# A change to a kernel

A Trainium2 kernel in raw Bass. Each change is traced through the code before it is run; then its result is given, and at the end why.

## The inputs

From the reference program:

~~~python
D_MODEL = 1024
BATCH = 1
SEQ = 1024
DEPTH = 1
D_MIX = 2 * D_MODEL
D_SSM = D_MIX // 2
SSM_HEAD_DIM = 64
SSM_HEADS = D_SSM // SSM_HEAD_DIM
SSM_GROUPS = 2
SSM_HEADS_PER_GROUP = SSM_HEADS // SSM_GROUPS
D_STATE = 128
D_CONV = 5
CHUNK = 128
D_XBC = D_SSM + 2 * SSM_GROUPS * D_STATE
D_ATTN = D_MIX - D_SSM
ATTN_HEADS = 8
ATTN_HEAD_DIM = D_ATTN // ATTN_HEADS // 2
ATTN_V_DIM = 2 * ATTN_HEAD_DIM
Q_BLOCK = 128
D_IN_PROJ = D_SSM + D_XBC + 2 * SSM_HEADS + 4 * D_ATTN
ALPHA = (2.0 * DEPTH) ** 0.25
BETA = (8.0 * DEPTH) ** -0.25
LN_EPS = 1e-5
RMS_EPS = 1e-5
_first_inputs = first_inputs
_narrow_inputs = first_inputs
CHUNK_2 = 64
D_MIX_2 = D_MODEL
HEAD_DIM = 64
GROUP_W = D_MIX_2 // 4
A_GROUPS = GROUP_W // HEAD_DIM
A_BLOCK = 128
B_HEADS = GROUP_W // HEAD_DIM
B_PREV_CHUNKS = 8
B_BAND = (B_PREV_CHUNKS + 1) * CHUNK_2
REL_CLIP = 128
C_HEADS = GROUP_W // HEAD_DIM
IDX_HEADS = 8
IDX_DIM = 64
TOPK_MAX = 256
T5_BUCKETS = 32
T5_MAX_DIST = 128
N_MEM = 256
def setup_inputs(seed=0):
    out = dict(first_inputs(seed))
    for name, value in second_inputs(seed + 1).items():
        if name != "x":
            out[name + "_2"] = value
    for name, value in third_inputs(seed + 2).items():
        if name != "x":
            out[name + "_3"] = value
    return out
def setup_inputs(seed=0):
    import zlib
    import numpy as np
    out = dict(_drawn_inputs(seed))
    spreads = {}
    factors = {'sinks_3': 2.82, 'norm_mlp_g_3': 2.714}
    for name, (base, spread) in spreads.items():
        noise = np.random.default_rng([zlib.crc32(name.encode()), seed]).standard_normal(out[name].shape)
        drawn = base * np.exp(spread * noise) if base else spread * noise
        out[name] = __import__('jax').numpy.asarray(drawn.astype(out[name].dtype))
    for name, factor in factors.items():
        out[name] = (out[name] * factor).astype(out[name].dtype)
    return out
~~~

## The kernel

This version passes the check below. Parts that the changes do not touch are left out, as marked.

~~~python
import math
from contextlib import ExitStack
import concourse.bass as bass
from concourse import mybir
P = 128
D = 1024
S = 1024
ST = S // P
KT = D // P
F32 = mybir.dt.float32
F32R = mybir.dt.float32r
ALU = mybir.AluOpType
# ... lines 13 to 37 left out
def shape_constants(np):
    eye = np.eye(P, dtype=np.float32)
# ... lines 40 to 57 left out
S_LEN = S
# ... lines 59 to 76 left out
    def at(self, name, n):
        return self[name], n + (TAKEN_OVER[name][1] if name in TAKEN_OVER else 0)
# ... lines 79 to 85 left out
    def __init__(self, S, name, lanes, order=()):
        self.sems, self.values, self.n = [S[f"{name}{i}"] for i in range(lanes)], [0] * lanes, 0
        self.order = list(order)
        self.at = {x: (self.sems[i % lanes], 16 * (i // lanes + 1)) for i, x in enumerate(self.order)}
    def start(self, e, name, out, in_):
        lane = self.n % len(self.sems)
        if self.values[lane]:
            e.wait_ge(self.sems[lane], self.values[lane])
        e.dma_start(out, in_).then_inc(self.sems[lane], 16)
        self.n, self.values[lane] = self.n + 1, self.values[lane] + 16
        if self.order:
            assert self.order[self.n - 1] == name, (self.order[self.n - 1], name)
        self.at[name] = (self.sems[lane], self.values[lane])
    def __getitem__(self, name):
        return self.at[name]
class Space:
    def __init__(self, nc, prefix, start, end):
        self.nc, self.prefix, self.at, self.end = nc, prefix, start, end
    def take(self, name, shape, dtype=F32):
        n = 4
        for k in shape[1:]:
            n *= k
        t = self.nc.alloc_sbuf_tensor_at(f"{self.prefix}_{name}", shape, dtype, offset=self.at)
        self.at += (n + 31) // 32 * 32
        assert self.at <= self.end, (self.prefix, name, self.at, self.end)
        return t[tuple(slice(None) for _ in shape)]
    def several(self, name, count, shape, dtype=F32):
        return [self.take(f"{name}{i}", shape, dtype) for i in range(count)]
# ... lines 114 to 124 left out
def columns(w, c0, n):
    return w[:, c0:c0 + n].rearrange("(k p) n -> p k n", p=P)
def products(pe, out, pairs):
    for i, (lhsT, rhs) in enumerate(pairs):
        last = pe.matmul(out, lhsT, rhs, start=i == 0, stop=i == len(pairs) - 1)
    return last
def natural(pe, out, xT, st, w, c0, n, more=()):
    return products(pe, out, [(xT[:, k, st * P:(st + 1) * P], w[:, k, c0:c0 + n]) for k in range(KT)] + list(more))
def flipped(pe, out, xT, s0, n, w, c0, m):
    return products(pe, out, [(w[:, k, c0:c0 + m], xT[:, k, s0:s0 + n]) for k in range(KT)])
def flipped_pair(pe, pair, xT, w, c0, m=P):
    for half in range(2):
        last = flipped(pe, pair[0:m, half * 512:(half + 1) * 512], xT, half * 512, 512, w, c0, m)
    return last
def transposed(pe, bank, blocks, eye):
    for i, b in enumerate(blocks):
        n = b.shape[0]
        last = pe.transpose(bank[:, i * P:i * P + n], b, eye[0:n, 0:n])
    return last
def parts_products(pe, out, pairs):
    n, i = 3 * len(pairs), 0
    for lhsT, rhs in pairs:
        for x, y in ((lhsT[0], rhs[0]), (lhsT[0], rhs[1]), (lhsT[1], rhs[0])):
            last = pe.matmul(out, x, y, start=i == 0, stop=i == n - 1)
            i += 1
    return last
# ... lines 151 to 179 left out
    sp, S, L, dr, m = K.sp, K.S, K.loads, K.dr, K.p1
# ... lines 181 to 191 left out
    for st in range(1, 3):
# ... lines 193 to 198 left out
    for st in range(3, ST):
# ... lines 200 to 208 left out
    a, S, m = K.a, K.S, K.p1
# ... lines 210 to 214 left out
    v, S, m = K.v, K.S, K.p1
    v.wait_ge(S["nw_hi"], item + 1)
    v.tensor_tensor(m.wlo[item % 4], m.stage[item % 2], m.whi[item % 4], ALU.subtract).then_inc(S["nw_lo"], 1)
def dve_norm(K):
    v, S, m = K.v, K.S, K.p1
# ... lines 220 to 225 left out
    def turned_lo(st):
        v.wait_ge(S["ln_hi"], st + 1)
        cols = slice(st * P, (st + 1) * P)
# ... lines 229 to 238 left out
    for st in range(ST):
# ... lines 240 to 258 left out
        w, st = n // ST, n % ST
        if st in (2, 4) and w + 1 < len(NAT) and 2 * (w + 1) + (st == 4) >= 4:
# ... lines 261 to 264 left out
    a, S, m = K.a, K.S, K.p1
# ... lines 266 to 273 left out
    for st in range(ST):
        a.wait_ge(S["ln_turned"], st + 1)
        a.activation(K.hThi[:, :, st * P:(st + 1) * P], by_k(K.pair[3]), ACT.Copy).then_inc(S["ln_hi"], 1)
        if st in (1, 2):
# ... lines 278 to 281 left out
        w, st = n // ST, n % ST
# ... lines 283 to 287 left out
def pe_norm(K):
    pe, S, m = K.pe, K.S, K.p1
    pe.wait_ge(*K.loads["eye"])
    def job(n):
        w, st = n // ST, n % ST
# ... lines 293 to 298 left out
        cols = slice(st * P, (st + 1) * P)
# ... lines 300 to 304 left out
    for st in range(ST):
# ... lines 306 to 316 left out
    g, S, m = K.g, K.S, K.p1
    g.wait_ge(S["half"], 1)
    def saved(n):
        w, half = NAT[n // ST]
# ... lines 321 to 324 left out
    for st in range(ST):
# ... lines 326 to 340 left out
    for st in range(ST - 3, ST):
# ... lines 342 to 368 left out
def item_quarter(K, n, pair, q):
    half, ks = q // 2, range(4 * (q % 2), 4 * (q % 2) + 4)
    ss = slice(half * 512, (half + 1) * 512)
# ... lines 372 to 379 left out
    sp, S, L, dr, m = K.sp, K.S, K.loads, K.dr, K.p2
# ... lines 381 to 398 left out
    pe, S, m = K.pe, K.S, K.p2
# ... lines 400 to 443 left out
    a, S, m = K.a, K.S, K.p2
# ... lines 445 to 495 left out
def dve_conv(K):
    v, S, vs, m = K.v, K.S, K.vs, K.p2
# ... lines 498 to 504 left out
    for raw in m.raw:
# ... lines 506 to 531 left out
    for r in range(12):
# ... lines 533 to 544 left out
        raw, acc = m.raw[r % 2], m.acc[r % 3]
# ... lines 546 to 568 left out
    g, S, m = K.g, K.S, K.p2
# ... lines 570 to 587 left out
        at = []
# ... lines 589 to 597 left out
    pe, S = K.pe, K.S
# ... lines 599 to 606 left out
        last = item_quarter(K, n, K.pair[0], q)
# ... lines 608 to 610 left out
    a, S, qk = K.a, K.S, K.p3.qk
# ... lines 612 to 620 left out
def dve_quarters(K, ks):
    v, S = K.v, K.S
    for k in ks:
        x = k // 2
        if k % 2:
# ... lines 626 to 628 left out
            hi, lo = K.p3.qk[x % 3]
# ... lines 630 to 635 left out
def sp_scan(K):
    sp, S, L, m = K.sp, K.S, K.loads, K.p3
# ... lines 638 to 658 left out
    def parts(x):
        cols = slice(x % 2 * 512, (x % 2 + 1) * 512)
        sp.wait_ge(S["qk_lo"], x + 1)
        for part in range(2):
# ... lines 663 to 685 left out
    pe, S, m = K.pe, K.S, K.p3
# ... lines 687 to 689 left out
        last = pe.matmul(K.pair[3][:, k * P:(k + 1) * P], m.y[c % 2][:, k * P:(k + 1) * P], m.diag[k // 4], start=True, stop=True)
    last.then_inc(S["sc_m"], 1)
def pe_scan(K):
    pe, S, m = K.pe, K.S, K.p3
# ... lines 694 to 731 left out
        for half in range(2):
# ... lines 733 to 779 left out
    a, S, m = K.a, K.S, K.p3
# ... lines 781 to 784 left out
        for part, (table, mask) in enumerate(((K.dtA_hi, K.upper), (K.dtA_lo, K.upper), (K.dtA_hi, K.lower))):
# ... lines 786 to 835 left out
    g, S, m = K.g, K.S, K.p3
# ... lines 837 to 888 left out
    v, S, lq = K.v, K.S, K.p4.lq
# ... lines 890 to 900 left out
    v, S, vs, m = K.v, K.S, K.vs, K.p3
# ... lines 902 to 938 left out
        half = slice(gr * 512, (gr + 1) * 512)
# ... lines 940 to 1017 left out
    S = K.S
# ... lines 1019 to 1022 left out
    for part in range(2):
        e.wait_ge(*K.loads[("qk_out", HALVES - 1, part)])
UNITS = A_HEADS * ST
def sp_att(K):
    sp, S, L, dr, m = K.sp, K.S, K.loads, K.dr, K.p4
# ... lines 1028 to 1045 left out
        for part in range(2):
# ... lines 1047 to 1049 left out
    for half in range(2):
        cols = slice(half * 512, (half + 1) * 512)
# ... lines 1052 to 1060 left out
def pe_att(K):
    pe, S, m = K.pe, K.S, K.p4
    pe.wait_ge(S["sc_exp"], 2 * ST)
    for r in range(UNITS + 5):
        if r < UNITS:
# ... lines 1066 to 1073 left out
            for i in range(2):
# ... lines 1075 to 1078 left out
                for half in range(2):
                    cols = slice(half * 512, (half + 1) * 512)
# ... lines 1081 to 1110 left out
    a, S, m = K.a, K.S, K.p4
# ... lines 1112 to 1139 left out
    v, S, vs, m = K.v, K.S, K.vs, K.p4
# ... lines 1141 to 1188 left out
    g, S, m = K.g, K.S, K.p4
# ... lines 1190 to 1202 left out
    S = K.S
    e.wait_ge(S["att_y"], UNITS)
    e.wait_ge(S["att_yc"], UNITS)
    for half in range(14, 16):
# ... lines 1207 to 1209 left out
    sp, S, L, m = K.sp, K.S, K.loads, K.p5
# ... lines 1211 to 1218 left out
        for st in range(4 * sh, 4 * sh + 4):
# ... lines 1220 to 1222 left out
    a, S, m = K.a, K.S, K.p5
# ... lines 1224 to 1239 left out
        last = a.activation(m.whi[g % 2], m.wstage[g % 2], ACT.Copy)
# ... lines 1241 to 1244 left out
    v, S, m = K.v, K.S, K.p5
# ... lines 1246 to 1255 left out
        last = v.tensor_tensor(m.wlo[g % 2], m.wstage[g % 2], m.whi[g % 2], ALU.subtract)
# ... lines 1257 to 1260 left out
    sp, S, L, m = K.sp, K.S, K.loads, K.p5
# ... lines 1262 to 1264 left out
    for st in range(4):
# ... lines 1266 to 1271 left out
    for st in range(4, ST):
# ... lines 1273 to 1279 left out
    pe, S, m = K.pe, K.S, K.p5
# ... lines 1281 to 1299 left out
    for n, kind in TAIL1:
# ... lines 1301 to 1318 left out
    a, S, m = K.a, K.S, K.p5
# ... lines 1320 to 1324 left out
    for n, kind in TAIL1:
# ... lines 1326 to 1340 left out
    g, S, m = K.g, K.S, K.p5
    att_over(K, g)
    for st in range(ST):
# ... lines 1344 to 1349 left out
def dve_out1(K):
    v, S, vs, m = K.v, K.S, K.vs, K.p5
# ... lines 1352 to 1355 left out
        v.scalar_tensor_tensor(r, r, ALPHA, K.pair[st % 4], ALU.mult, ALU.add).then_inc(S["pj_res"], 1)
    def first(st):
# ... lines 1358 to 1367 left out
    def second(st):
# ... lines 1369 to 1396 left out
    def low(st):
        cols = slice(st * P, (st + 1) * P)
        v.wait_ge(S["pj_hT"], st + 1)
        v.tensor_tensor(K.h2lo[:, :, cols], by_k(turn_pair(K, st)), K.h2hi[:, :, cols], ALU.subtract).then_inc(S["pj_hlo"], 1)
# ... lines 1401 to 1403 left out
    for st in range(4, ST):
        residual(st)
    for st in range(4):
# ... lines 1407 to 1423 left out
def project_one_over(K, e):
    e.wait_ge(K.S["pj_hT"], ST)
    e.wait_ge(K.S["pj_hlo"], ST)
    e.wait_ge(K.S["pj_h2"], ST)
    for st in range(4, ST):
        e.wait_ge(*K.stores[("b1p", st)])
K_ORDER = (0, 1, 2, 3, 6, 7, 4, 5)
EARLY_K = 6
# ... lines 1432 to 1436 left out
def act_part_y(K, q, out):
    a, S, o = K.a, K.S, K.project["b2p"]
    src, hi, _ = part_y(K, q, out)
    if q == 0 and not out:
        a.wait_ge(S["at_sc"], ALL_UNITS)
    if q >= 2:
        a.wait_ge(S["pj_mm"], o.n0 + 2 * q - 2)
    if out:
        a.wait_ge(S["at_gate"], A_UNITS // 2 + 2 * (q + 1))
    else:
        for i in range(2):
            a.wait_ge(*K.loads[("b2p", "y", q, i)])
    a.activation(hi, src, ACT.Copy).then_inc(S["py_hi"], 1)
def dve_part_y(K, q, out):
    v, S = K.v, K.S
    src, hi, lo = part_y(K, q, out)
    v.wait_ge(*S.at("py_hi", 2 * q + out + 1))
    v.tensor_tensor(lo, src, hi, ALU.subtract).then_inc(S["py_lo"], 1)
def act_part_w(K, c):
    a, S, o = K.a, K.S, K.project["b2p"]
    ks = slice(K_ORDER[2 * c], K_ORDER[2 * c] + 2)
    for half in range(2):
        if c == 0:
            a.wait_ge(*K.loads[("b2p", "w", half)])
        a.activation(o.whi[half][:, ks], o.w[half][:, ks], ACT.Copy).then_inc(S["pw_hi"], 1)
def dve_part_w(K, c):
    v, S, o = K.v, K.S, K.project["b2p"]
    ks = slice(K_ORDER[2 * c], K_ORDER[2 * c] + 2)
    for half in range(2):
        v.wait_ge(*S.at("pw_hi", 2 * c + half + 1))
        v.tensor_tensor(o.wlo[half][:, ks], o.w[half][:, ks], o.whi[half][:, ks], ALU.subtract).then_inc(S["pw_lo"], 1)
def sp_quarter(K, q):
    o = K.project["b2p"]
    cols = slice(q * 2 * P, (q + 1) * 2 * P)
    for i, (k0, k1) in enumerate(((0, 4), (6, 8))):
# ... lines 1472 to 1474 left out
        K.loads.start(K.sp, ("b2p", "y", q, i), o.y[q][:, 4 * i:4 * i + k1 - k0], o.yT_dram[k0:k1, :, cols].rearrange("k p s -> p k s"))
def sp_project(K, p):
    sp, S, L, o = K.sp, K.S, K.loads, K.project[p]
    attend_over(K, sp)
    for q in (2, 3):
# ... lines 1480 to 1485 stand in the diff
        L.start(sp, (p, "h", st), o.h[st % 2], o.h_dram[st * P:(st + 1) * P, :])
    sp.wait_ge(S["pj_mm"], o.n0 + ST)
    for name, tile, src in o.ahead:
        L.start(sp, name, tile, src)
def pe_project(K, p):
    pe, S, o = K.pe, K.S, K.project[p]
    for r in range(ST + 2):
        st = r - 2
        if st >= 0:
            if st == 0:
                pe.wait_ge(S["at_gate"], ALL_UNITS // 4)
            if st >= 2:
# ... lines 1498 to 1503 stand in the diff
                pe.wait_ge(S["pj_res"], o.n0 + r - 1)
            elif r == 0:
                pe.wait_ge(S["at_shift"], ALL_UNITS)
            for c in range(KT // 2):
# ... lines 1508 to 1511 left out
                for half in range(2):
                    for j in (2 * c, 2 * c + 1):
                        hi = o.yhi[q % 2][:, j, cols]
                        lo = o.out_lo[:, j - EARLY_K, r * P:(r + 1) * P] if out else o.ylo[q][:, j, cols]
# ... lines 1516 to 1519 left out
def dve_project(K, p):
    v, S, vs, o = K.v, K.S, K.vs, K.project[p]
# ... lines 1522 to 1524 left out
    for r in range(ST + 1):
# ... lines 1526 to 1528 left out
        st = r - 1
        if st >= 0:
# ... lines 1531 to 1535 left out
            v.wait_ge(S["pj_std"], o.n0 + st + 1)
            norm_scale(K, v, s, x, x, o.g, o.b).then_inc(S["pj_r"], 1)
            v.wait_ge(S["pj_r"], o.n0 + st + 1)
            h2, s = o.h2[st % 2], K.stat[(2 * st + 1) % 12]
            if st >= 2:
                v.wait_ge(S["pj_turned"], o.n0 + st - 1)
# ... lines 1542 to 1544 left out
            if o.b2 is not None:
# ... lines 1546 to 1548 left out
                v.wait_ge(S["pj_std2"], o.n0 + st + 1)
                norm_scale(K, v, s, h2, x, o.g2, o.b2).then_inc(S["pj_h2"], 1)
            else:
                square_stats(K, v, s, h2, x, RMS3_EPS).then_inc(S["pj_var2"], 1)
                v.wait_ge(S["pj_std2"], o.n0 + st + 1)
                square_scale(K, v, s, h2, x, o.g2).then_inc(S["pj_h2"], 1)
        if r < ST:
# ... lines 1556 to 1558 left out
            v.wait_ge(S["pj_mm"], o.n0 + r + 1)
            v.wait_ge(*K.loads[(p, "h", r)])
            v.scalar_tensor_tensor(x, o.h[r % 2], ALPHA, K.pair[r % 2], ALU.mult, ALU.add).then_inc(S["pj_res"], 1)
            v.wait_ge(S["pj_res"], o.n0 + r + 1)
# ... lines 1563 to 1567 left out
def act_project(K, p):
    a, S, o = K.a, K.S, K.project[p]
# ... lines 1570 to 1572 left out
    for r in range(ST + 2):
# ... lines 1574 to 1576 left out
        st = r - 2
        if st >= 0:
            a.wait_ge(S["pj_turned"], o.n0 + st + 1)
            a.activation(o.hT[:, :, st * P:(st + 1) * P], by_k(K.pair[2 + st % 2]), ACT.Copy).then_inc(S["pj_hT"], 1)
        st = r - 1
        if 0 <= st < ST:
            a.wait_ge(S["pj_var"], o.n0 + st + 1)
            root(a, K.stat[(2 * st) % 12][:, 14:15]).then_inc(S["pj_std"], 1)
            a.wait_ge(S["pj_var2"], o.n0 + st + 1)
            s = K.stat[(2 * st + 1) % 12]
            root(a, s[:, 14:15] if o.b2 is not None else s[:, 1:2]).then_inc(S["pj_std2"], 1)
def pool_project(K, p):
    g, S, o = K.g, K.S, K.project[p]
    for st in range(ST):
        g.wait_ge(S["pj_h2"], o.n0 + st + 1)
        K.stores.start(g, (p, st), o.next_dram[st * P:(st + 1) * P, :], o.h2[st % 2] if o.b2 is not None else o.r[st % 3])
def project_over(K, e, p):
    o = K.project[p]
    e.wait_ge(K.S["pj_hT"], o.n0 + ST)
    e.wait_ge(K.S["pj_h2"], o.n0 + ST)
    e.wait_ge(K.S["pj_mm"], o.n0 + ST)
    for st in range(4, ST):
        e.wait_ge(*K.stores[(p, st)])
# ... lines 1600 to 1609 left out
    sp, S, L, dr, m = K.sp, K.S, K.loads, K.dr, K.p1
# ... lines 1611 to 1616 left out
    pe, S = K.pe, K.S
# ... lines 1618 to 1626 left out
    a, S = K.a, K.S
# ... lines 1628 to 1631 left out
    sp, S, L = K.sp, K.S, K.loads
# ... lines 1633 to 1641 left out
    sp, S, L, m = K.sp, K.S, K.loads, K.p2
# ... lines 1643 to 1645 left out
    pe, S, m = K.pe, K.S, K.p2
# ... lines 1647 to 1658 left out
        last = natural(pe, K.bank[7][:, i * 256:(i + 1) * 256], m.memT, i, m.wkv, 256, 256)
    last.then_inc(S["mem_mm"], 1)
def act_memory(K, i):
    a, S, m = K.a, K.S, K.p2
# ... lines 1663 to 1669 left out
    v, S, m = K.v, K.S, K.p2
# ... lines 1671 to 1673 left out
    sp, S, L, m = K.sp, K.S, K.loads, K.p2
    sp.wait_ge(S["mem_lo"], 1)
    sp.wait_ge(S["mem_out"], 3)
    for part in range(2):
# ... lines 1678 to 1680 left out
    for part in range(2):
# ... lines 1682 to 1708 left out
        for at, event in list(due):
# ... lines 1710 to 1712 left out
        n, half = HALVES2[q[1]]
# ... lines 1714 to 1734 left out
    kind, i = ITEMS2[m]
    if kind in ("ik", "iq"):
        for to in range(2):
            e.wait_ge(*K.stores[("stack", m, was, to)])
    elif kind in ("u", "z"):
# ... lines 1740 to 1754 left out
    kind, i = ITEMS2[n]
# ... lines 1756 to 1770 left out
def dve_item2(K, n):
# ... lines 1772 to 1774 left out
    hi, lo = (w[:, :, 0:m] for w in weights2(K, n))
# ... lines 1776 to 1780 left out
def pool_item2(K, n):
    g, m = K.g, K.t2
    w = rows_of(n)
    hi, lo = (x[:, :, 0:w] for x in weights2(K, n))
# ... lines 1785 to 1791 left out
    n, half = HALVES2[x]
# ... lines 1793 to 1796 left out
    at, out = 0, {}
# ... lines 1798 to 1805 left out
def pe_half_quarter(K, x, part):
    pe, S, m = K.pe, K.S, K.t2
    n, half = HALVES2[x]
    hi, lo = weights2(K, n)
    w = rows_of(n)
    ss = slice(half * 512, (half + 1) * 512)
# ... lines 1812 to 1826 left out
def act_half(K, x):
    a, S = K.a, K.S
    n, half = HALVES2[x]
    kind, i = ITEMS2[n]
    w, bank = rows_of(n), K.bank[x % 2]
    ss = slice(half * 512, (half + 1) * 512)
# ... lines 1833 to 1839 left out
    a.activation(row2(K, n, 0, kind in PARTED)[0:w, ss], bank[0:w], func, bias=bias).then_inc(S["p1_act"], 1)
    for item in SPLIT_AFTER.get(x, ()):
        act_item2(K, item)
def dve_half(K, x):
    v, S = K.v, K.S
    n, half = HALVES2[x]
    kind, i = ITEMS2[n]
    if kind in PARTED:
        w = rows_of(n)
        ss = slice(half * 512, (half + 1) * 512)
# ... lines 1850 to 1860 left out
    sp, S, L, dr, m = K.sp, K.S, K.loads, K.dr, K.t2
# ... lines 1862 to 1883 left out
    pe, S, m = K.pe, K.S, K.t2
# ... lines 1885 to 1887 left out
        for part in range(2):
# ... lines 1889 to 1929 left out
    a, S, m = K.a, K.S, K.t2
# ... lines 1931 to 1942 left out
        elif event[0] in ("iw", "t"):
# ... lines 1944 to 1954 left out
    v, S, vs, m = K.v, K.S, K.vs, K.t2
    v.wait_ge(S["p1_read"], misc2(K, ("t", "v", 1)) + 1)
    for st in range(ST):
# ... lines 1958 to 1967 left out
    for st in range(ST):
# ... lines 1969 to 1975 left out
        self.K, self.steps = K, self.run()
# ... lines 1977 to 1979 left out
        K = self.K
        v, S, vs = K.v, K.S, K.vs
# ... lines 1982 to 2004 left out
    v, S, vs, m = K.v, K.S, K.vs, K.t2
# ... lines 2006 to 2053 left out
    g, S, m = K.g, K.S, K.t2
# ... lines 2055 to 2057 left out
        for part in range(2):
# ... lines 2059 to 2069 left out
    g, S, m = K.g, K.S, K.t2
# ... lines 2071 to 2114 left out
        for part in ([1] if kind in ("bv", "dv") else range(PASSED[kind])):
# ... lines 2116 to 2237 left out
def dve_attend(K, top):
# ... lines 2239 to 2245 left out
    for r in range(ALL_UNITS + 6):
# ... lines 2247 to 2281 left out
        if u >= 0 and u % 4 == 3:
# ... lines 2283 to 2289 left out
            cols = slice(t * P, (t + 1) * P)
# ... lines 2291 to 2293 left out
            v.tensor_tensor(C.outT[:, :, cols], K.bank[4 + u // 4 % 2][:, 0:256].rearrange("p (a s) -> p a s", a=2), A.gate[:, :, cols], ALU.mult).then_inc(S["at_gate"], 1)
# ... lines 2295 to 2342 left out
HV = KT // 2
PAD3 = CONV3 - 1
def tap_steps(K):
    v, S, vs, m = K.v, K.S, K.vs, K.m3
    for i in range(4):
        v.wait_ge(S["g3_gated"], i + 1)
# ... lines 2349 to 2362 left out
def sp_gate(K):
# ... lines 2364 to 2374 left out
    L.start(sp, "w_qk", K.slot[2], columns(K.w3, 0, 512))
    sp.wait_ge(S["g3_mm"], 7)
    L.start(sp, "w_v3", K.slot[0][:, :, 0:256], columns(K.w3, 512, 256))
    sp.wait_ge(S["g3_mm"], 8)
# ... lines 2379 to 2395 stand in the diff
        for h in (2 * i, 2 * i + 1):
            if h == 0:
                pe.wait_ge(*K.loads["hot3"])
                pe.wait_ge(*K.loads["tab3"])
            if h >= 4:
                pe.wait_ge(S["win_copied"], h - 3)
            products(pe, K.bank[4 + h % 4][:, 0:WIN_LEN], [(m.tab[:, h:h + 1].to_broadcast([32, P]), m.hot)]).then_inc(S["win_mm"], 1)
def act_gate(K):
    a, S, m = K.a, K.S, K.m3
    project_over(K, a, "b2p")
    for i in range(4):
        a.wait_ge(S["g3_mm"], 2 * i + 1)
        if i:
            a.wait_ge(S["g3_gated"], i)
        a.activation(m.sig, K.pair[0], ACT.Sigmoid).then_inc(S["g3_sig"], 1)
        for h in (2 * i, 2 * i + 1):
# ... lines 2412 to 2414 left out
            a.activation(m.row, K.bank[4 + h % 4][:, 0:WIN_LEN], ACT.Copy).then_inc(S["win_copied"], 1)
def pool_gate(K):
# ... lines 2417 to 2420 left out
    for h in range(NH):
        scratch = K.win_dram[h]
        g.wait_ge(S["win_copied"], h + 1)
# ... lines 2424 to 2426 left out
def dve_gate(K, taps):
# ... lines 2428 to 2431 left out
    for i in range(4):
        v.wait_ge(S["g3_mm"], 2 * i + 2)
        v.wait_ge(S["g3_sig"], i + 1)
        v.tensor_tensor(m.pad[i][:, PAD3:], K.pair[1], m.sig, ALU.mult).then_inc(S["g3_gated"], 1)
# ... lines 2436 to 2444 left out
    v.tensor_tensor(m.bias, m.bias, over(m.win, 1, NH), ALU.add).then_inc(S["g3_small"], 1)
def pe_qkv3(K):
# ... lines 2447 to 2464 stand in the diff
    a, S, m = K.a, K.S, K.m3
    a.wait_ge(S["q3_edge"], 2)
    for r in range(ST + 2):
        st = r - 2
        if st >= 0:
            a.wait_ge(S["q3_turned"], st + 1)
            cols = slice(st * P, (st + 1) * P)
            for g in range(NKV):
                rr = slice(g * HD, (g + 1) * HD)
                a.activation(m.qT[rr, :, g, cols], K.pair[2 + st % 2][rr, 0:512].rearrange("p (i s) -> p i s", i=4), ACT.Copy)
            a.activation(m.kT[:, cols], K.pair[2 + st % 2][:, 512:640], ACT.Copy).then_inc(S["q3_out"], 1)
        if r < ST:
            pair, s = K.pair[r % 2], K.stat[r]
# ... lines 2478 to 2488 stand in the diff
    v, S, vs, m = K.v, K.S, K.vs, K.m3
# ... lines 2490 to 2493 left out
    for st in range(ST):
        raw, sq, s = m.raw[st % 2], m.sq[st % 3], K.stat[st]
        v.wait_ge(S["q3_sq"], st + 1)
        then(v.tensor_reduce(s[:, 0:10], by_head(sq), mybir.AxisListType.X, ALU.add))
# ... lines 2498 to 2503 stand in the diff
        v.tensor_tensor(by_head(sq[:, 512:640]), by_head(raw)[:, NH:10], m.gqk[:, NH:10], ALU.mult).then_inc(S["q3_scaled"], 1)
# ... lines 2505 to 2517 left out
def pe_mix(K, st):
# ... lines 2519 to 2521 left out
    transposed(pe, K.bank[6 + n % 2], [m.ys[(2 * st + 1) % 3][:, k * P:(k + 1) * P] for k in range(HV)], K.eye).then_inc(S["wn_turned"], 1)
def pe_window(K):
# ... lines 2524 to 2526 left out
    for r in range(N + 3):
# ... lines 2528 to 2531 left out
        if i is not None:
            if i == 0:
                pe.wait_ge(S["taps"], 4)
            else:
                pe.wait_ge(*S.at("n3_copied", i))
            transposed(pe, K.bank[3], [m.acc[k][:, i * P:(i + 1) * P] for k in range(4)], K.eye).then_inc(S["n3_turned"], 1)
        u = r - 3
        if 0 <= u < N:
# ... lines 2540 to 2543 left out
            products(pe, K.bank[4 + st % 2][:, h * HD:(h + 1) * HD],
                     [(m.turned[u % 4][:, k], m.vv[:, t0 + k, (h // 4) * HD:(h // 4 + 1) * HD]) for k in range(n)]).then_inc(S["wn_av"], 1)
        u = r - 2
        if 0 <= u < N:
# ... lines 2548 to 2552 left out
            transposed(pe, K.bank[6 + bank % 2], [m.maps[u % 4][:, k * P:(k + 1) * P] for k in range(n)], K.eye).then_inc(S["wn_turned"], 1)
# ... lines 2554 to 2570 left out
def act_out_weights(K, r):
    place = out_weights(K, r, K.a)
    if place:
# ... lines 2574 to 2576 left out
        K.a.activation(K.m4.whi[half][:, ks], K.slot[1 + half][:, ks], ACT.Copy).then_inc(K.S["o3_whi"], 1)
def dve_out_weights(K, r):
    place = out_weights(K, r, K.v)
    if place:
        c, half, ks = place
        K.v.wait_ge(*K.S.at("o3_whi", c + 1))
        K.v.tensor_tensor(K.m4.wlo[half][:, ks], K.slot[1 + half][:, ks], K.m4.whi[half][:, ks], ALU.subtract).then_inc(K.S["o3_wlo"], 1)
# ... lines 2584 to 2588 left out
def dve_parts(K, st):
    m, mixT = K.m4, K.m3.mixT
    K.v.wait_ge(*K.S.at("n3_mix", 2 * st + 1))
    K.v.tensor_tensor(mix_lo(K, st)[:, 0:HV], mixT[:, 0:HV, st * P:(st + 1) * P], m.mhi[st % 2][:, 0:HV], ALU.subtract).then_inc(K.S["n3_mlo"], 1)
def act_window(K):
    a, S, m = K.a, K.S, K.m3
    N = ST * NH
    for r in range(N + 2):
# ... lines 2597 to 2617 left out
        if i is not None:
            a.wait_ge(*S.at("n3_turned", i + 1))
            a.activation(K.m3n.y[:, i], K.bank[3], ACT.Copy).then_inc(S["n3_copied"], 1)
# ... lines 2621 to 2624 left out
def power(K, x):
    return K.g.tensor_tensor(x, x, K.half.to_broadcast([P, x.shape[1]]), ALU.pow)
def pool_window(K):
    g, S = K.g, K.S
    for r in range(ST * NH):
        u = r - 4
        if u >= 0 and u % NH == NH - 1:
            st = u // NH
            g.wait_ge(*S.at("wn_ms", st + 1))
            power(K, K.stat[(2 * st + 1) % 12][:, 1:2]).then_inc(S["wn_root"], 1)
        i = norm3_tile(r, 3)
        if i is not None:
            g.wait_ge(*S.at("n3_ms", i + 1))
            power(K, K.m3n.rs0[:, i:i + 1]).then_inc(S["n3_root"], 1)
def window_scaled(K, st):
# ... lines 2640 to 2642 left out
    v.scalar_tensor_tensor(z, y, K.stat[(2 * st + 1) % 12][:, 1:2], m.ga, ALU.mult, ALU.mult).then_inc(S["wn_z"], 1)
# ... lines 2644 to 2653 left out
def dve_window(K, taps):
# ... lines 2655 to 2661 left out
    for r in range(N + 1):
# ... lines 2663 to 2666 left out
        if u < N:
# ... lines 2668 to 2674 left out
            if h == NH - 1:
                v.wait_ge(*S.at("wn_exp", u + 1))
                v.tensor_tensor(s[:, 0:NH], s[:, 0:NH], m.neg_sink, ALU.subtract).then_inc(S["wn_sink"], 1)
# ... lines 2678 to 2686 left out
        if i is not None:
            v.wait_ge(*S.at("n3_copied", i + 1))
# ... lines 2689 to 2702 left out
def sp_out3(K):
    sp, S, L, n, m = K.sp, K.S, K.loads, K.m3n, K.m4
# ... lines 2705 to 2709 left out
    L.start(sp, "gm", m.gm, rows(K.dr["norm_mlp_g_3"][0]))
    sp.wait_ge(*S.at("wn_copied", ST * NH + ST))
# ... lines 2712 to 2719 stand in the diff
        if st < 2:
            pe.wait_ge(*S.at("wn_copied", ST * NH + ST - 1 + st))
# ... lines 2722 to 2724 left out
        transposed(pe, K.bank[6 + st % 2], [n.z[st % 3][:, k * P:(k + 1) * P] for k in range(HV)], K.eye).then_inc(S["n3_turned"], 1)
    def part(r, conv):
        hi, lo, first = m.mhi[r % 2], mix_lo(K, r), HV if conv else 0
        pe.wait_ge(*S.at("n3_mlo", 2 * r + conv + 1))
        for half in range(2):
            for k in range(first, first + HV):
                for i, (x, w) in enumerate(((hi, m.whi), (hi, m.wlo), (lo, m.whi))):
                    last = pe.matmul(K.pair[r % 2][:, half * 512:(half + 1) * 512], x[:, k], w[half][:, k], start=k + i == 0, stop=k + i == KT + 1)
        return last
    pe.wait_ge(*S.at("o3_wlo", 8))
# ... lines 2735 to 2757 stand in the diff
        a.wait_ge(*S.at("n3_y", st + 1))
        a.activation(n.y[:, st], n.y[:, st], ACT.Silu).then_inc(S["n3_silu"], 1)
# ... lines 2760 to 2763 left out
        silu(st)
    mixed(0)
# ... lines 2766 to 2778 stand in the diff
def pool_out3(K):
    g, S, n = K.g, K.S, K.m3n
    for st in range(3):
        g.wait_ge(*S.at("n3_ms", ST + st + 1))
        power(K, n.rs[:, st:st + 1]).then_inc(S["n3_root"], 1)
        if st == 0:
            g.wait_ge(*S.at("wn_ms", ST))
            power(K, K.stat[(2 * ST - 1) % 12][:, 1:2]).then_inc(S["wn_root"], 1)
    for r in range(ST + 1):
        if r + 3 < ST:
            g.wait_ge(*S.at("n3_ms", ST + r + 4))
            power(K, n.rs[:, r + 3:r + 4]).then_inc(S["n3_root"], 1)
        st = r - 1
        if st >= 0:
            g.wait_ge(*S.at("o3_ms", st + 1))
            power(K, K.stat[st][:, 1:2]).then_inc(S["o3_root"], 1)
def dve_out3(K):
    v, S, vs, n, m = K.v, K.S, K.vs, K.m3n, K.m4
    def then(instruction):
        vs.mark(instruction)
        v.wait_ge(vs.sem, vs.n)
# ... lines 2800 to 2807 left out
    def mixed(st):
# ... lines 2809 to 2811 left out
        v.tensor_tensor(mix_lo(K, st)[:, HV:KT], by_k(K.bank[6 + st % 2]), m.mhi[st % 2][:, HV:KT], ALU.subtract).then_inc(S["n3_mlo"], 1)
# ... lines 2813 to 2823 left out
    v.wait_ge(*S.at("wn_z", ST))
    squares(1)
# ... lines 2826 to 2843 stand in the diff
            if st >= 2:
                v.wait_ge(*S.at("o3_turned", st - 1))
            v.wait_ge(*S.at("o3_x", st + 1))
# ... lines 2847 to 2857 stand in the diff
def mlp_pairs():
    return [(kind, fb, i) for kind, fb in ITEMS for i in range(FB if kind == "up" else ST)]
def mlp_emptied(K, use):
    n = K.mlp_uses.index(use)
    if n < 4:
        return K.S.at("o3_lo", ST)
    kind, fb, i = K.mlp_uses[n - 4]
    return K.S.at("ml_relu", FB * fb + i + 1) if kind == "up" else K.S.at("ml_acc", ST * fb + i + 1)
def item_source(K, n):
    kind, fb = ITEMS[n]
# ... lines 2868 to 2888 stand in the diff
                for half in range(2):
                    ss = slice(half * 512, (half + 1) * 512)
                    last = parts_products(pe, pair[:, ss], [((hi[:, k, cols], lo[:, k, cols]), (K.m4.hi[:, k, ss], K.m4.lo[:, k, ss])) for k in range(KT)])
                last.then_inc(S["ml_up"], 1)
        else:
            pe.wait_ge(*S.at("ml_alo", FB * (fb + 1)))
            for st in range(ST):
                pair, cols = K.pair[K.mlp_uses.index((kind, fb, st)) % 4], slice(st * P, (st + 1) * P)
                pe.wait_ge(*mlp_emptied(K, (kind, fb, st)))
                for half in range(2):
                    ss = slice(half * 512, (half + 1) * 512)
# ... lines 2900 to 2921 stand in the diff
            continue
        for f in range(FB):
            i = FB * fb + f
            pair = K.pair[K.mlp_uses.index((kind, fb, f)) % 4]
            a.wait_ge(*S.at("ml_up", i + 1))
# ... lines 2927 to 2933 left out
            if f == 0:
                weights_split(K, n + 1, True, False)
# ... lines 2936 to 2942 stand in the diff
                i = FB * fb + f
                tmp = m.tmp[i % 3]
# ... lines 2945 to 2947 left out
                v.tensor_tensor(m.act[fb % 3][1][:, f], tmp, m.act[fb % 3][0][:, f], ALU.subtract).then_inc(S["ml_alo"], 1)
                if f == 0:
                    weights_split(K, n + 1, False, True)
        else:
            for st in range(ST):
# ... lines 2953 to 2956 left out
                v.tensor_tensor(K.m4.x3[:, st], K.m4.x3[:, st], pair, ALU.add).then_inc(S["ml_acc"], 1)
# ... lines 2958 to 2965 left out
SLOT_BYTES = 4 * KT * 512
# ... lines 2967 to 3036 left out
def block_two_memory(nc, K):
# ... lines 3038 to 3068 left out
    def stage(kind, order, k0, last):
# ... lines 3070 to 3093 left out
    first = lambda t: max(0, t - 4)
# ... lines 3095 to 3121 left out
        o.ylo.append(Space(nc, "b2outq", at, TOP).take(f"ylo{q}", [P, EARLY_K, 2 * P], F32R))
    assert a.at + 4 * EARLY_K * 2 * P <= mid0 and c.at + 4 * EARLY_K * 2 * P <= TOP
# ... lines 3124 to 3130 stand in the diff
    m.mixT, m.acc = keep.take("mixT", [P, KT, S_LEN]), keep.several("acc", 4, [P, S_LEN])
    mid = K.area1 + HT_BYTES // 2
# ... lines 3133 to 3138 left out
    m.qT, m.kT, m.vv = a.take("q", [P, 4, NKV, S_LEN]), a.take("k", [P, S_LEN]), a.take("v", [P, ST, P])
    m.gqk, m.win = a.take("gqk", [P, 10, HD]), a.take("win", [P, WIN])
    m.neg_sink, m.bias, m.ga = a.take("sink", [P, NH]), a.take("bias", [P, NH, WIN]), a.take("ga", [P, W2])
# ... lines 3142 to 3147 stand in the diff
    out_at, acc_at = TOP - 2 * HT_BYTES, K.area1 + HT_BYTES
    o = K.m4 = Part()
    o.hi = Space(nc, "b3h4a", K.area1, acc_at).take("hi", [P, KT, S_LEN], F32R)
    b, a = Space(nc, "b3outw", acc_at, keep.at), Space(nc, "b3out", out_at, TOP)
    o.x3, o.lo = a.take("x3", [P, ST, D]), a.take("lo", [P, KT, S_LEN], F32R)
    o.gm = b.take("gm", [P, D])
    o.lo0 = Space(nc, "b3out0", b.at + 4 * D, keep.at).take("lo", [P, KT, P], F32R)
# ... lines 3155 to 3167 left out
    w, b = K.m5, Space(nc, "b3mlp0", K.area0, K.area1)
    w.act = [(b.take(f"acthi{i}", [P, FB, S_LEN], F32R), b.take(f"actlo{i}", [P, FB, S_LEN], F32R)) for i in range(2)]
    b = Space(nc, "b3mlp1", acc_at, keep.at)
    w.act.append((b.take("acthi2", [P, FB, S_LEN], F32R), b.take("actlo2", [P, FB, S_LEN], F32R)))
    w.tmp = Space(nc, "b3mlp", keep.at, out_at).several("relu", 3, [P, S_LEN])
    slots = Space(nc, "b3mlpw", K.area0 - 3 * SLOT_BYTES, K.area0)
# ... lines 3174 to 3179 stand in the diff
    for st in range(ST):
        order += [("h", st - 1)] * (st > 0) + [("nat", st - 3)] * (st >= 3)
# ... lines 3182 to 3185 left out
    order += store_order_two() + [("b2y", k) for k in (2, 3, 6, 7)] + [("b2p", st) for st in range(ST)]
# ... lines 3187 to 3286 left out
def column_layouts(np, arrays):
    def cols(a):
# ... lines 3289 to 3313 left out
~~~

## The check

Each version is built for the chip and then run in the instruction-level simulator with its race detector on. The run must end, and the outputs must be finite and agree with the reference within bounds. A version can fail by a data race, a semaphore race, a deadlock, NaN or inf, wrong values, a read of memory that it has not written, or a refusal by the build. The simulator fills memory that was never written with NaN and refuses most reads of bytes that still belong to an earlier tile.

## Change 1, to the kernel above

~~~diff
--- before.py
+++ after.py
@@ -1480,6 +1480,7 @@
         sp_quarter(K, q)
     for name, tile, vec in o.vectors:
         L.start(sp, (p, name), tile, rows(vec))
+    L.start(sp, "w_g0", K.m3.wg0, columns(K.w3, 1280, P))
     for st in range(ST):
         if st >= 2:
             sp.wait_ge(S["pj_res"], o.n0 + st - 1)
@@ -1498,6 +1499,10 @@
                 pe.wait_ge(S["pj_hT"], o.n0 + st - 1)
             pe.wait_ge(S["pj_h2"], o.n0 + st + 1)
             transposed(pe, K.pair[2 + st % 2], [o.h2[st % 2][:, k * P:(k + 1) * P] for k in range(KT)], K.eye).then_inc(S["pj_turned"], 1)
+        if r == ST:
+            pe.wait_ge(*K.loads["w_g0"])
+            pe.wait_ge(S["pj_hT"], o.n0 + ST // 2)
+            gate_first(K, 0)
         if r < ST:
             q, cols = r // 2, slice(r % 2 * P, (r % 2 + 1) * P)
             if r >= 2:
@@ -2379,17 +2384,22 @@
     L.start(sp, "w_out3_0", K.slot[1], columns(K.dr["w_out_3"][0], 0, 512))
     sp.wait_ge(S["q3_mm"], ST)
     L.start(sp, "w_out3_1", K.slot[2], columns(K.dr["w_out_3"][0], 512, 512))
+def gate_first(K, half):
+    return flipped(K.pe, K.bank[half], K.hT, half * 512, 512, K.m3.wg0, 0, P)
 def pe_gate(K):
     pe, S, m = K.pe, K.S, K.m3
-    project_over(K, pe, "b2p")
+    pe.wait_ge(S["pj_hT"], K.project["b2p"].n0 + ST)
     for i in range(4):
         if i == 0:
-            pe.wait_ge(*K.loads["w_g"])
+            gate_first(K, 1).then_inc(S["g3_mm"], 1)
         else:
+            if i == 1:
+                pe.wait_ge(*K.loads["w_g"])
             pe.wait_ge(S["g3_sig"], i)
-        flipped_pair(pe, K.pair[0], K.hT, K.slot[0], i * P).then_inc(S["g3_mm"], 1)
+            flipped_pair(pe, K.pair[0], K.hT, K.slot[0], i * P).then_inc(S["g3_mm"], 1)
         if i == 0:
             pe.wait_ge(*K.loads["w_u"])
+            pe.wait_ge(S["pj_res"], K.project["b2p"].n0 + ST)
         else:
             pe.wait_ge(S["g3_gated"], i)
         flipped_pair(pe, K.pair[1], K.hT, K.slot[1], i * P).then_inc(S["g3_mm"], 1)
@@ -2447,18 +2457,22 @@
     pe, S, m = K.pe, K.S, K.m3
     for name in ("w_qk", "w_v3"):
         pe.wait_ge(*K.loads[name])
-    pe.wait_ge(S["g3_gated"], 4)
-    pe.wait_ge(S["win_copied"], 8)
     for r in range(ST + 2):
         st = r - 2
         if st >= 0:
+            if st == 0:
+                pe.wait_ge(S["win_copied"], 8)
             if st >= 2:
                 pe.wait_ge(S["q3_out"], st - 1)
             pe.wait_ge(S["q3_scaled"], st + 1)
             transposed(pe, K.pair[2 + st % 2], [m.sq[st % 3][:, i * P:(i + 1) * P] for i in range(5)], K.eye).then_inc(S["q3_turned"], 1)
         if r < ST:
-            if r >= 2:
-                pe.wait_ge(S["q3_sq"], r - 1)
+            if r == 0:
+                pe.wait_ge(S["g3_sig"], 4)
+            elif r == 1:
+                pe.wait_ge(S["g3_gated"], 4)
+            else:
+                pe.wait_ge(S["q3_v"], r - 1)
             natural(pe, K.pair[r % 2][:, 0:512], K.hT, r, K.slot[2], 0, 512)
             natural(pe, K.pair[r % 2][:, 512:768], K.hT, r, K.slot[0], 0, 256).then_inc(S["q3_mm"], 1)
 def act_qkv3(K):
@@ -2478,11 +2492,11 @@
             a.wait_ge(S["q3_mm"], r + 1)
             if r >= 2:
                 a.wait_ge(S["q3_scaled"], r - 1)
-            a.activation(m.raw[r % 2], pair[:, 0:640], ACT.Copy)
-            a.activation(m.vv[:, r], pair[:, 640:768], ACT.Copy)
             if r >= 3:
                 a.wait_ge(S["q3_turned"], r - 2)
             a.activation(m.sq[r % 3], pair[:, 0:640], ACT.Square, scale=HD ** -0.5).then_inc(S["q3_sq"], 1)
+            a.activation(m.raw[r % 2], pair[:, 0:640], ACT.Copy).then_inc(S["q3_raw"], 1)
+            a.activation(m.vv[:, r], pair[:, 640:768], ACT.Copy).then_inc(S["q3_v"], 1)
             a.wait_ge(S["q3_ms"], r + 1)
             root(a, s[:, 0:10]).then_inc(S["q3_root"], 1)
 def dve_qkv3(K, taps):
@@ -2498,6 +2512,7 @@
         v.tensor_scalar(s[:, 0:10], s[:, 0:10], RMS3_EPS, None, ALU.add).then_inc(S["q3_ms"], 1)
         v.wait_ge(S["q3_root"], st + 1)
         then(v.reciprocal(s[:, 0:10], s[:, 0:10]))
+        v.wait_ge(S["q3_raw"], st + 1)
         then(v.tensor_tensor(by_head(raw), by_head(raw), over(s[:, 0:10], 2, HD), ALU.mult))
         vs.mark(v.tensor_tensor(sq[:, 0:512].rearrange("p (i a e) -> p a i e", a=NKV, e=HD), raw[:, 0:512].rearrange("p (a i e) -> p a i e", a=NKV, e=HD),
                                 m.gqk[:, 0:NH].rearrange("p (a i) e -> p a i e", a=NKV), ALU.mult))
@@ -2712,8 +2727,9 @@
     for st in range(ST):
         L.start(sp, ("x3", st), m.x3[:, st], K.x3_dram[st * P:(st + 1) * P, :])
     sp.wait_ge(*S.at("n3_z", ST))
-    for i in range(2):
-        L.start(sp, ("mlp", i), item_tiles(K.m5.stage[i], i), item_source(K, i))
+    L.start(sp, ("mlp", 0), item_tiles(mlp_place(K, 0)[0], 0), item_source(K, 0))
+    sp.wait_ge(*S.at("o3_mm", ST))
+    L.start(sp, ("mlp", 1), item_tiles(mlp_place(K, 1)[0], 1), item_source(K, 1))
 def pe_out3(K):
     pe, S, n, m = K.pe, K.S, K.m3n, K.m4
     def turned(st):
@@ -2735,23 +2751,24 @@
     part(0, 0)
     turned(0)
     pe_mix(K, ST - 1)
-    for r in range(ST + 2):
-        if r < ST:
-            if r >= 2:
-                pe.wait_ge(*S.at("o3_x", r - 1))
-            elif r == 1:
-                pe.wait_ge(*S.at("n3_copied", ST))
-            if r:
-                part(r, 0)
-            part(r, 1).then_inc(S["o3_mm"], 1)
+    for r in range(ST):
+        if r >= 2:
+            pe.wait_ge(*S.at("o3_x", r - 1))
+        elif r == 1:
+            pe.wait_ge(*S.at("n3_copied", ST))
+        if r:
+            part(r, 0)
+        part(r, 1).then_inc(S["o3_mm"], 1)
         if r + 1 < ST:
             turned(r + 1)
-        st = r - 2
-        if st >= 0:
-            if st:
-                pe.wait_ge(*S.at("o3_lo", st))
-            pe.wait_ge(*S.at("o3_h", st + 1))
-            transposed(pe, K.pair[2], [m.h[st % 2][:, k * P:(k + 1) * P] for k in range(KT)], K.eye).then_inc(S["o3_turned"], 1)
+        if r:
+            row_turned(K, r - 1)
+def row_turned(K, st):
+    pe, S, m = K.pe, K.S, K.m4
+    if st:
+        pe.wait_ge(*S.at("o3_lo", st))
+    pe.wait_ge(*S.at("o3_h", st + 1))
+    transposed(pe, K.pair[2], [m.h[st % 2][:, k * P:(k + 1) * P] for k in range(KT)], K.eye).then_inc(S["o3_turned"], 1)
 def act_out3(K):
     a, S, n, m = K.a, K.S, K.m3n, K.m4
     def silu(st):
@@ -2766,13 +2783,15 @@
     act_mix(K, ST - 1)
     for st in range(3, ST):
         silu(st)
-    for r in range(ST + 2):
+    for r in range(ST + 1):
         if r + 1 < ST:
             if r:
                 a.wait_ge(*S.at("o3_mm", r))
             act_parts(K, r + 1)
             mixed(r + 1)
-        st = r - 2
+        if r == ST - 2:
+            weights_split(K, 0, True, False)
+        st = r - 1
         if st >= 0:
             a.wait_ge(*S.at("o3_turned", st + 1))
             a.activation(m.hi[:, :, st * P:(st + 1) * P], by_k(K.pair[2]), ACT.Copy).then_inc(S["o3_hi"], 1)
@@ -2826,18 +2845,18 @@
     mixed(0)
     squares(2)
     finished(1)
-    for r in range(ST + 2):
+    for r in range(ST + 1):
+        if r + 1 < ST:
+            dve_parts(K, r + 1)
         squares(r + 3)
         finished(r + 2)
-        if r + 1 < ST:
-            dve_parts(K, r + 1)
         if r < ST:
             v.wait_ge(*K.loads[("x3", r)])
             v.wait_ge(*S.at("o3_mm", r + 1))
             v.tensor_tensor(m.x3[:, r], m.x3[:, r], K.pair[r % 2], ALU.add).then_inc(S["o3_x"], 1)
         mixed(r + 1)
-        st = r - 1
-        if 0 <= st < ST:
+        st = r
+        if st < ST:
             h, s = m.h[st % 2], K.stat[st]
             if st == 0:
                 v.wait_ge(*K.loads["gm"])
@@ -2847,11 +2866,13 @@
             square_stats(K, v, s, h, m.x3[:, st], RMS3_EPS).then_inc(S["o3_ms"], 1)
             v.wait_ge(*S.at("o3_root", st + 1))
             v.scalar_tensor_tensor(h, m.x3[:, st], s[:, 1:2], m.gm, ALU.mult, ALU.mult).then_inc(S["o3_h"], 1)
-        st = r - 2
+        st = r - 1
         if st >= 0:
             v.wait_ge(*S.at("o3_hi", st + 1))
             cols = slice(st * P, (st + 1) * P)
             v.tensor_tensor(m.lo[:, :, cols], by_k(K.pair[2]), m.hi[:, :, cols], ALU.subtract).then_inc(S["o3_lo"], 1)
+        if r == ST - 2:
+            weights_split(K, 0, False, True)
 FB = 2
 BLOCKS = DFF // (FB * P)
 ITEMS = [("up", 0)] + [x for f in range(1, BLOCKS) for x in (("up", f), ("down", f - 1))] + [("down", BLOCKS - 1)]
@@ -2868,21 +2889,43 @@
     if kind == "up":
         return K.dr["w_mlp_up_3"][0][:, fb * FB * P:(fb + 1) * FB * P].rearrange("(k p) n -> p k n", p=P)
     return K.dr["w_mlp_down_3"][0][fb * FB * P:(fb + 1) * FB * P, :].rearrange("(k p) n -> p k n", p=P)
+def mlp_place(K, n):
+    m = K.m5
+    if n == 0:
+        return m.stage[0], m.hi0, m.lo0
+    return m.raw1 if n == 1 else m.stage[n % 2], m.whi[n % 2], m.wlo[n % 2]
 def item_tiles(ap, n):
     return ap.rearrange("p (k n) -> p k n", k=KT if ITEMS[n][0] == "up" else FB)
 def sp_mlp(K):
     sp, S, L, m = K.sp, K.S, K.loads, K.m5
     for n in range(2, len(ITEMS)):
-        sp.wait_ge(*S.at("ml_wlo", n - 1))
-        L.start(sp, ("mlp", n), item_tiles(m.stage[n % 2], n), item_source(K, n))
+        if n < 4:
+            sp.wait_ge(*S.at("ml_up", FB))
+        else:
+            sp.wait_ge(*S.at("ml_wlo", n - 1))
+        L.start(sp, ("mlp", n), item_tiles(mlp_place(K, n)[0], n), item_source(K, n))
 def pe_mlp(K):
     pe, S, m = K.pe, K.S, K.m5
-    pe.wait_ge(*S.at("o3_lo", ST))
     for n, (kind, fb) in enumerate(ITEMS):
-        hi, lo = item_tiles(m.whi[n % 2], n), item_tiles(m.wlo[n % 2], n)
+        hi, lo = (item_tiles(w, n) for w in mlp_place(K, n)[1:])
         pe.wait_ge(*S.at("ml_wlo", n + 1))
         act_hi, act_lo = m.act[fb % 3]
-        if kind == "up":
+        if n == 0:
+            for half in range(2):
+                for f in range(FB):
+                    if half == 0:
+                        if f == 0:
+                            pe.wait_ge(*S.at("o3_lo", ST // 2))
+                        pe.wait_ge(*S.at("o3_x", ST - 1 + f))
+                    elif f == 0:
+                        pe.wait_ge(*S.at("o3_lo", ST))
+                    ss, cols = slice(half * 512, (half + 1) * 512), slice(f * P, (f + 1) * P)
+                    last = parts_products(pe, K.pair[f][:, ss], [((hi[:, k, cols], lo[:, k, cols]), (K.m4.hi[:, k, ss], K.m4.lo[:, k, ss])) for k in range(KT)])
+                    if half:
+                        last.then_inc(S["ml_up"], 1)
+                    elif f == 0:
+                        row_turned(K, ST - 1)
+        elif kind == "up":
             for f in range(FB):
                 pair, cols = K.pair[K.mlp_uses.index((kind, fb, f)) % 4], slice(f * P, (f + 1) * P)
                 pe.wait_ge(*mlp_emptied(K, (kind, fb, f)))
@@ -2900,22 +2943,24 @@
                     last = parts_products(pe, pair[:, ss], [((act_hi[:, k, cols], act_lo[:, k, cols]), (hi[:, k, ss], lo[:, k, ss])) for k in range(FB)])
                 last.then_inc(S["ml_down"], 1)
 def weights_split(K, n, hi, lo):
-    e, S, m = (K.a if hi else K.v), K.S, K.m5
+    e, S = (K.a if hi else K.v), K.S
     if n >= len(ITEMS):
         return
+    stage, high, low = mlp_place(K, n)
     if hi:
         e.wait_ge(*K.loads[("mlp", n)])
-        if n >= 2:
+        if n == 2:
+            e.wait_ge(*S.at("ml_wlo", 2))
+        elif n >= 3:
             kind, fb = ITEMS[n - 2]
             e.wait_ge(*S.at("ml_up" if kind == "up" else "ml_down", (FB if kind == "up" else ST) * (fb + 1)))
-        e.activation(m.whi[n % 2], m.stage[n % 2], ACT.Copy).then_inc(S["ml_whi"], 1)
+        e.activation(high, stage, ACT.Copy).then_inc(S["ml_whi"], 1)
     if lo:
         e.wait_ge(*S.at("ml_whi", n + 1))
-        e.tensor_tensor(m.wlo[n % 2], m.stage[n % 2], m.whi[n % 2], ALU.subtract).then_inc(S["ml_wlo"], 1)
+        e.tensor_tensor(low, stage, high, ALU.subtract).then_inc(S["ml_wlo"], 1)
 def act_mlp(K):
     a, S, m = K.a, K.S, K.m5
     a.wait_ge(*S.at("o3_lo", ST))
-    weights_split(K, 0, True, False)
     for n, (kind, fb) in enumerate(ITEMS):
         if kind == "down":
             weights_split(K, n + 1, True, False)
@@ -2936,7 +2981,6 @@
 def dve_mlp(K):
     v, S, m = K.v, K.S, K.m5
     v.wait_ge(*S.at("o3_lo", ST))
-    weights_split(K, 0, False, True)
     for n, (kind, fb) in enumerate(ITEMS):
         if kind == "up":
             for f in range(FB):
@@ -3124,7 +3168,7 @@
     o.out_lo = Space(nc, "b2outT", mid0 + 12 * 1024, ring0).take("low", [P, 2, S_LEN], F32R)
     K.x3_dram = o.next_dram = dram("b3in_spill", (S_LEN, D))
     o.vectors = [("bias", o.bias, K.dr["b_out_2"][0]), ("g", o.g, K.dr["ln_g_2"][0]), ("b", o.b, K.dr["ln_b_2"][0]), ("g2", o.g2, K.dr["norm_mix_g_3"][0])]
-    o.ahead = [("w_g", K.slot[0], columns(K.w3, 1280, 512)), ("w_u", K.slot[1], columns(K.w3, 768, 512))]
+    o.ahead = [("w_g", K.slot[0][:, :, P:512], columns(K.w3, 1280 + P, 512 - P)), ("w_u", K.slot[1], columns(K.w3, 768, 512))]
 def block_three_memory(nc, K):
     keep, m = Space(nc, "b3keep", K.area1, TOP), Part()
     K.m3 = m
@@ -3142,6 +3186,7 @@
     m.maps, m.turned = a.several("maps", 4, [P, WIN]), a.several("turned", 4, [P, 2, P])
     m.raw, m.sq = spare.several("raw", 2, [P, 640]), spare.several("sq", 3, [P, 640])
     m.row = spare.take("toe", [P, WIN_LEN])
+    m.wg0 = Space(nc, "b3wg", a.at - 4 * P * KT - 96, a.at).take("first", [P, KT, P])
     hot_at = a.at
     m.hot, m.tab = a.take("hot", [32, WIN_LEN]), a.take("tab", [32, NH])
     K.win_dram = [nc.dram_tensor(f"win{h}", (P, WIN_LEN), F32).ap() for h in range(NH)]
@@ -3174,6 +3219,9 @@
     w.stage = slots.several("stage", 2, [P, 2 * S_LEN])
     parts = slots.several("part", 4, [P, 2 * S_LEN], F32R)
     w.whi, w.wlo = parts[0::2], parts[1::2]
+    first = Space(nc, "b3mlpw", K.slots0, K.slots0 + SLOT_BYTES)
+    w.lo0, w.hi0 = first.several("first", 2, [P, 2 * S_LEN], F32R)
+    w.raw1 = Space(nc, "b3mlpw", K.slots0 + SLOT_BYTES, K.area0).take("second", [P, 2 * S_LEN])
     K.mlp_uses = mlp_pairs()
 def store_order():
     order = []
~~~

### Trace

1. Hunks in order.
 - `sp_project`: new load `w_g0` into `K.m3.wg0`.
 - `pe_project`: at r == 8, `gate_first(K, 0)` into bank 0.
 - `pe_gate`: `gate_first(K, 1)` into bank 1; `project_over` becomes a wait on `pj_hT`; a `pj_res` wait precedes `K.pair[1]`.
 - `pe_qkv3`: the opening waits `g3_gated` and `win_copied` move inward; `q3_sq` becomes `q3_v`.
 - `act_qkv3`/`dve_qkv3`: Square goes first; new `q3_raw` and `q3_v`.
 - `sp_out3`: the second MLP load waits on `o3_mm`.
 - `pe_out3`, `act_out3`, `dve_out3`: the tail is shortened by one row of lag; row statistics use `st = r`, transposes `r - 1`; the first weight split moves in.
 - MLP: `mlp_place`, `hi0`, `lo0`, `raw1`; item 0 runs half by half.
 - Memory: `wg0`, `first`, `second`; the `w_g` load shrinks to columns 128..511.

2. Bank 0 at r == 8. Could `gate_first(K, 0)` overwrite an unread projection? `K.pair[0]` last held row 6. At r = 8 the PE has waited for `pj_h2` at n0 + 7. DVE produces that in its iteration 7, after the row-6 residual of iteration 6 (`pj_res`, which DVE also waits on). The operand is hT columns 0..511, rows 0..3, covered by `pj_hT` at n0 + 4. Bank 1 belonged to the same row. This closes.

3. `pe_gate`. The removed waits covered `pj_h2`, `pj_mm` and the stores. PE writes only PSUM here: `pair[1]` has the new `pj_res` n0 + 8, and banks 4..7 were emptied by ACT under `pj_hT` n0 + 8. The shrunk `w_g` puts column 1280 + 128 at slot column 128, so `i * P` for i = 1..3 still addresses the right weights, and i = 0 uses `wg0`. `g3_mm` still rises twice per i.

4. `wg0` bytes: it takes 4096 bytes from `a.at - 4192`, over the four `turned` tiles (4 × 1024) and 96 bytes of the last map. Those are written in the window phase, after `g3_mm`. Whether a project tile lies there is in left-out lines, so no fault is shown.

5. `pe_qkv3`. Row 0 writes `pair[0]`, whose last reader is sigmoid 4 (`g3_sig` 4). Row 1 writes `pair[1]`, last read for `g3_gated` 4. From row 2, `q3_v` r - 1 comes after Square, raw and v in ScalarE's queue, which the Trainium skill's PSUM page calls strict FIFO. Bank 4 waits for `win_copied` 8 at st = 0. DVE touches raw only after `q3_raw` st + 1. Before rewriting sq at r = 3, ACT has `q3_turned` 1. This closes.

6. Weight tiles. Stage is 2 × 8192 bytes, one 16384-byte slot. If `K.slots0` equals `K.area0 - 3 * SLOT_BYTES`, then `lo0` lies on `stage[0]` and `hi0` on `stage[1]`; the subtract is an exact in-place overlap. `raw1` would lie on `whi[0]`; the write of `whi[0]` for item 2 waits for `ml_wlo` 2, after DVE has read `raw1`. The definition of `slots0` is left out.

7. PE, ACT and DVE in the out3 loop, r = 0. DVE: `dve_parts(1)` needs ACT's `act_parts(1)`, which at r = 0 has no `o3_mm` wait. Then come `squares(3)`, `finished(2)`, `o3_mm` 1 (PE part(0, 1)), `o3_x` 1 and `mixed(1)`, which needs ACT's `mixed(1)` and PE's `turned(1)`. For r = 4: PE `row_turned(3)` needs `o3_lo` 3 and `o3_h` 4, both from DVE iteration 3; DVE's `o3_lo` 4 needs `o3_hi` 4 from ACT iteration 4. Among these three engines no cycle appears.

8. The fourth engine in that loop is Pool, and `pool_out3` has no hunk. DVE now takes `st = r` and executes
 `square_stats(...).then_inc(S["o3_ms"], 1)` followed by `v.wait_ge(*S.at("o3_root", st + 1))`.
 Is the root delivered in time? Pool's loop reads: `if r + 3 < ST: g.wait_ge(*S.at("n3_ms", ST + r + 4))`, a power, then `st = r - 1` with `o3_ms` st + 1 and the power that increments `o3_root`. Thus `o3_root` 1 comes in Pool's iteration 1, behind its wait for `n3_ms` ST + 5 = 13.

9. Who raises `n3_ms` to 13? Pool's prologue waits for ST + 1..ST + 3 and the first loop trip for ST + 4, matching squares 0, 1, 2 and then `squares(3)`. The body of `squares` is left out, but these waits and `rs[:, st]` tie one increment to each tile. DVE has run `squares(1)` and `squares(2)` before the loop and `squares(r + 3)` = `squares(3)` in iteration 0. That leaves 12. `squares(4)` comes in DVE iteration 1, after `dve_parts(K, 2)`.

10. By hand, first trip. Pool: prologue done; r = 0 waits for 12, met; st = -1 does nothing; r = 1 has 4 < 8 and waits for 13. DVE iteration 0: raises `o3_ms` to 1 and waits for `o3_root` 1. Pool needs `squares(4)`, which sits behind that DVE wait in program order; DVE needs Pool's iteration 1. Each queue is in order, so neither moves.

11. Did the old order have the same shape? Then `st = r - 1`: DVE iteration 1 ran `squares(4)` first and only afterwards waited for `o3_root` 1, so Pool's 13 was already reached. One row less lag in DVE against unchanged Pool order closes the cycle. The later middle trip (r = 3 needing `squares(7)`) would meet the same pattern; the last trips (r + 3 ≥ 8 in Pool) would not, but the first trip is never passed.

12. MLP item 0 does its first half (f = 0, then f = 1 in the other pair) with `row_turned(7)` between; it waits for `o3_lo` 4 and `o3_x` 7 and 8. That lies behind the stall.

13. Weighing: the gate and qkv changes close on printed waits. The tile overlays depend on unseen lines and show no fault. The DVE–Pool cycle at the first out3 row is independent of timing and comes before the MLP. The forecast is that the run stops with DVE waiting on `o3_root` and Pool on `n3_ms`.

Verdict before the run: it deadlocks (chance of passing: 4 in 100).

### Result

The version deadlocked.

~~~text
DeadlockException: Deadlock detected!
simulate(): machine quiescent with 47 timeline(s) still parked — deadlock:
  core 0 I-14842: parked on SemWait { wait: SyncWait { sync_type: semaphore, id: 229, ant_name: Some("ln_hi"), wait_mode: sem_ge_imm, wait_value: Some(9), wait_reg: None }, receive_overhead_ns: 29 }
  core 0 I-1875: parked on SemWait { wait: SyncWait { sync_type: semaphore, id: 155, ant_name: Some("conv_raw"), wait_mode: sem_ge_imm, wait_value: Some(20), wait_reg: None }, receive_overhead_ns: 0 }
  core 0 I-22117: parked on SemWait { wait: SyncWait { sync_type: semaphore, id: 194, ant_name: Some("ln_lo"), wait_mode: sem_ge_imm, wait_value: Some(9), wait_reg: None }, receive_overhead_ns: 8 }
[cut]
~~~

## Trying a fix

Step 10 found this DVE–Pool cycle. The cut message shows neither partner by name; `at` adds takeover counts, so `ln_hi` 9 and `ln_lo` 9 are likely first-row waits (8 + 1), and `conv_raw` 20 likely a wait for 8. Pool must serve `o3_ms` r + 1 before `n3_ms` ST + r + 5.

~~~diff
--- before.py
+++ after.py
@@ -2804,12 +2804,10 @@
             g.wait_ge(*S.at("wn_ms", ST))
             power(K, K.stat[(2 * ST - 1) % 12][:, 1:2]).then_inc(S["wn_root"], 1)
-    for r in range(ST + 1):
+    for r in range(ST):
         if r + 3 < ST:
             g.wait_ge(*S.at("n3_ms", ST + r + 4))
             power(K, n.rs[:, r + 3:r + 4]).then_inc(S["n3_root"], 1)
-        st = r - 1
-        if st >= 0:
-            g.wait_ge(*S.at("o3_ms", st + 1))
-            power(K, K.stat[st][:, 1:2]).then_inc(S["o3_root"], 1)
+        g.wait_ge(*S.at("o3_ms", r + 1))
+        power(K, K.stat[r][:, 1:2]).then_inc(S["o3_root"], 1)
 def dve_out3(K):
     v, S, vs, n, m = K.v, K.S, K.vs, K.m3n, K.m4
~~~

Pool's trip r now follows DVE's iteration r: `squares(r + 3)` feeds the first power, then `square_stats` of row r feeds the second. Both semaphores keep eight increments in this tail's row order, and no tile moves. The remaining risk is a second fault hidden behind the stall: the earlier write of `m.h`, the weight tiles at `K.slots0`, or a taken-over semaphore whose old waits are left out. The printed waits close, so passing is more likely than not. Chance of passing: 72 in 100.

The patched version passed the check.

The run confirms the cause and the patch; a chip did not run the patched version. The patch cures the fault: Pool answers row r before it waits for the next trip's `n3_ms`, no wait is dropped, and DVE keeps its shorter lag. The try's readings of `ln_hi`, `ln_lo` and `conv_raw` guess at the left-out `TAKEN_OVER`. The other hunks ran only together, so none is proven alone.

## Why change 1 failed

Each engine issues in order, so a semaphore wait holds back everything behind it in that queue; the code's waits and the strict FIFO of the PSUM page give the rule. Before the change, DVE's lag of one row put `squares(4)` ahead of its first wait for `o3_root`, so Pool's lag of one row did no harm. A chip would hang too.

The trace in hindsight. The forecast was right, and steps 8 to 10 decided it and hold. The count of 12 recounts correctly from Pool's waits, though the body of `squares` is left out. Step 11 correctly names the protection in the old order.

Step 4 counts 96 bytes too many: 4096 bytes from `a.at - 4192` end 96 bytes before the end of the last `turned` tile. Steps 4 and 6 rested on left-out neighbours and on an assumed `K.slots0`. The patched version keeps those overlays and the gate and qkv3 changes, and the check found no fault in them. Step 7 confined itself to three engines and was completed by step 8.

To carry over. When a change removes one row of lag from an engine's loop, run the first trip of every engine that answers it, including one whose code has no hunk. Check that the answer is not queued behind a wait for the asker's next trip.
